# A change to a kernel

A Trainium2 kernel in Tile. Each change is traced through the code before it is run; then its result is given, and at the end why.

## The inputs

From the reference program:

~~~python
D_MODEL = 2048
BATCH = 1
SEQ = 256
DEPTH = 1
N_MIXERS = 3
HEAD_DIM = 64
N_HEADS = D_MODEL // HEAD_DIM
BRANCH = N_HEADS * HEAD_DIM
N_KV_A = N_HEADS // 8
KV_A = N_KV_A * HEAD_DIM
WINDOW = 128
BLOCK = 128
NORM_EPS = 1e-6
NEG = -1e30
A_COLS = BRANCH + 2 * KV_A + BRANCH
B_COLS = 4 * BRANCH
C_COLS = 4 * BRANCH + N_HEADS
HEAD_DIM_2 = 128
MOBA_HEADS = 8
MOBA_BLOCK = 256
MOBA_TOPK = 3
DSA_HEADS = 8
IDX_HEADS = 16
IDX_DIM = 64
DSA_TOPK_MAX = 256
D_FF = 4 * D_MODEL
ROPE_THETA = 10000.0
Q_CHUNK = 32
RMS_EPS = 1e-6
MOBA_W = MOBA_HEADS * HEAD_DIM_2
DSA_W = DSA_HEADS * HEAD_DIM_2
IN_SIZES = (3 * MOBA_W, 3 * DSA_W, IDX_HEADS * IDX_DIM, IDX_DIM, IDX_HEADS, D_MODEL, D_MODEL)
D_IN = 3 * MOBA_W + 3 * DSA_W + IDX_HEADS * IDX_DIM + IDX_DIM + IDX_HEADS + 2 * D_MODEL
_drawn_inputs = setup_inputs
def setup_inputs(seed=0):
    out = dict(first_inputs(seed))
    for name, value in second_inputs(seed + 1).items():
        if name != "x":
            out[name + "_2"] = value
    return out
def setup_inputs(seed=0):
    import zlib
    import numpy as np
    out = dict(_drawn_inputs(seed))
    spreads = {}
    factors = {'g_post': 2.715,
     'g_pre_mix_2': 2.948,
     'g_post_mix_2': 65.128,
     'g_pre_ffn_2': 69.134,
     'g_post_ffn_2': 120.921}
    for name, (base, spread) in spreads.items():
        noise = np.random.default_rng([zlib.crc32(name.encode()), seed]).standard_normal(out[name].shape)
        drawn = base * np.exp(spread * noise) if base else spread * noise
        out[name] = __import__('jax').numpy.asarray(drawn.astype(out[name].dtype))
    for name, factor in factors.items():
        out[name] = (out[name] * factor).astype(out[name].dtype)
    return out
~~~

## The kernel

This version passes the check below. Parts that the changes do not touch are left out, as marked.

~~~python
import contextlib
import math
import numpy as np
import concourse.bacc as bacc
import concourse.bass as bass
import concourse.tile as tile
from concourse import mybir
from concourse.bass_utils import run_bass_kernel_spmd
F32 = mybir.dt.float32
F32R = mybir.dt.float32r
AF = mybir.ActivationFunctionType
ALU = mybir.AluOpType
AX = mybir.AxisListType
PSUM = bass.MemoryType.PSUM
DRAM = bass.MemoryType.DRAM
T = 256
ADA_RATE = 0.32
GATE_RATE = 0.75
D = 2048
KT = D // 128
NEG = -1e30
SENT = -3e38
EPS = 1e-6
D_FF = 8192
FF_ROUND = 1024
N_ROUND = D_FF // FF_ROUND
SWA_SLOPES = [float(np.float32(2.0) ** np.float32(-8.0 * (i + 1) / 32)) for i in range(32)]
W2_UNITS = {"qi": [6144, 6656],
            "dsa": [(3072 + 512 * h, 4096 + 512 * h, 5120 + 512 * h) for h in range(2)],
            "moba": [(512 * h, 1024 + 512 * h, 2048 + 512 * h) for h in range(2)],
            "ga": [7248 + 512 * j for j in range(4)],
            "gb": [9296 + 512 * j for j in range(4)]}
def _build(nc, tc, I, OUT, top):
    def pool(es, name, bufs, **kw):
        return es.enter_context(tc.tile_pool(name=name, bufs=bufs, **kw))
    pc = pool(top, "pc", 1)
# ... lines 37 to 42 left out
    ptr = pool(top, "ptr", 3, space=PSUM)
    patt = pool(top, "patt", 1, space=PSUM)
    V, A, G, PE = nc.vector, nc.scalar, nc.gpsimd, nc.tensor
    def const(name, shape):
        t = pc.tile(shape, F32, name=name)
        nc.sync.dma_start(t, I[name])
        return t
    def bank(p, name):
        return p.tile([128, 512], F32, name=name)
    def half_tile(slot):
        return pht.tile([128, 2, 8, T], F32R, name=slot)
    def lhs(ht, hl, k, t):
        return ht[k // 8][:, hl, k % 8, t * 128:(t + 1) * 128]
    def split(src, shape, tag, pl):
        wh = pl.tile(shape, F32R, name="wh" + tag)
        wl = pl.tile(shape, F32R, name="wl" + tag)
        A.activation(wh, src, AF.Copy)
        V.tensor_tensor(wl, src, wh.bitcast(F32), op=ALU.subtract)
        return wh, wl
    def mm3(ps, ht, k, t, wh, wl, start, stop):
        PE.matmul(ps, lhs(ht, 0, k, t), wh, start=start, stop=False)
        PE.matmul(ps, lhs(ht, 0, k, t), wl, start=False, stop=False)
        PE.matmul(ps, lhs(ht, 1, k, t), wh, start=False, stop=stop)
    side, urgent = [], []
    def step(gens):
        while gens:
            try:
                next(gens[0])
                return
            except StopIteration:
                gens.pop(0)
    def drain(gens):
        while gens:
            step(gens)
    extra = []
    nsplit = [0]
    def split_pool():
        nsplit[0] += 1
        return extra[0] if extra and nsplit[0] % 9 >= 5 else psp
    def unit(w, u, ht, done, k0=0, nk=16, rate=0.0, lag=0, before=None, pace=0):
        ps = [bank(pacc, "acc") for _ in range(2)]
        parts = []
        due = 0.0
        nh = nk // 2
        def mms(t, n):
            wh, wl = parts[n]
            for kk in range(2):
                k = 2 * n + kk
                mm3(ps[t], ht, k0 + k, t, wh[:, kk], wl[:, kk], k == 0, k == nk - 1)
            if n == nh - 1:
                done(t, ps[t])
        for n in range(nh + lag):
            if n < nh:
                if n % 2 == 0:
                    if before:
                        before(n // 2)
                    rw = praw.tile([128, 4, 512], F32, name="rw")
                    src = w[u, n // 2].rearrange("p (k f) -> p k f", k=4)
                    if before and n == 0:
                        nc.sync.dma_start(rw[:, 0:2], src[:, 0:2])
                        nc.sync.dma_start(rw[:, 2:4], src[:, 2:4])
                    else:
                        nc.sync.dma_start(rw, src)
                parts.append(split(rw[:, 2 * (n % 2):2 * (n % 2) + 2], [128, 2, 512], "", split_pool()))
                mms(0, n)
            if n >= lag:
                mms(1, n - lag)
            for _ in range(pace):
                step(urgent)
            due += rate
            while due >= 1.0:
                step(side)
                due -= 1.0
    def evict_split(ht, k, t, src, n, scale=1.0):
        h = ht[k // 8]
        kk = k % 8
        oh = h[:, 0, kk:kk + n, t * 128:(t + 1) * 128]
        ol = h[:, 1, kk:kk + n, t * 128:(t + 1) * 128]
        A.activation(oh, src, AF.Copy, scale=scale)
        if scale == 1.0:
            V.tensor_tensor(ol, src, oh.bitcast(F32), op=ALU.subtract)
        else:
            V.scalar_tensor_tensor(ol, src, scale, oh.bitcast(F32), op0=ALU.mult, op1=ALU.subtract)
    def v3(ap, n=4):
        return ap.rearrange("p (k f) -> p k f", k=n)
    def to_operand(ht, k, t, nat, scale=1.0):
        tr = bank(ptr, "tr")
        for i in range(4):
            PE.transpose(tr[:, i * 128:(i + 1) * 128], nat[:, i * 128:(i + 1) * 128], ident)
        evict_split(ht, k, t, v3(tr), 4, scale)
    def rstd(ss, name):
        v = pst.tile([128, 1], F32, name=name + "v")
        r = pst.tile([128, 1], F32, name=name + "r")
        V.tensor_scalar(v, ss, 1.0 / D, EPS, op0=ALU.mult, op1=ALU.add)
        G.tensor_tensor(r, v, mhalf, op=ALU.pow)
        return r
    def scalar_of(src, c, name):
        o = pst.tile([128, 1], F32, name=name)
        V.tensor_scalar(o, src, c, None, op0=ALU.mult)
        return o
    mhalf = pc.tile([128, 1], F32, name="mhalf")
    V.memset(mhalf, -0.5)
    ones = pc.tile([128, 128], F32, name="ones")
    V.memset(ones, 1.0)
    gpre = const("gpre", [128, KT])
    P1 = contextlib.ExitStack()
    pada = pool(P1, "pada", 3)
    pa = pool(P1, "pa", 1)
    hA = [half_tile("A"), half_tile("B")]
    def load_xT(c):
        xr = pa.tile([128, 4, T], F32, name="xr", bufs=2)
        nc.sync.dma_start(xr, I["xT"][:, 4 * c:4 * c + 4])
        for i in range(4):
            k = 4 * c + i
            g = gpre[:, k:k + 1]
            oh = hA[k // 8][:, 0, k % 8]
            A.activation(oh, xr[:, i], AF.Copy, scale=g)
            V.scalar_tensor_tensor(hA[k // 8][:, 1, k % 8], xr[:, i], g, oh.bitcast(F32),
                                   op0=ALU.mult, op1=ALU.subtract)
    kv = [None, None]
    def keep(t, ps):
        kv[t] = ps
    unit(I["win1"], 0, hA, keep, before=load_xT)
    ident = const("ident", [128, 128])
    cT = const("cT", [128, KT])
    bT = const("bT", [128, 4, KT])
    gmixT = const("gmixT", [128, KT])
    gffnT = const("gffnT", [128, KT])
    distM = [const("dist0", [128, 128]), const("dist1", [128, 256])]
    causal = [const("caus0", [128, 128]), const("caus1", [128, 256])]
    sinkb = pc.tile([128, 32], F32, name="sinkb")
    nc.sync.dma_start(sinkb, I["sinks"][:].partition_broadcast(128))
    rope128 = const("rope128", [128, 2, 2, 64])
    rope64 = const("rope64", [128, 2, 2, 32])
    cs = pc.tile([128, KT], F32, name="cs")
    A.activation(cs, cT, AF.Tanh, scale=0.5)
    V.scalar_tensor_tensor(cs, cs, 1.0, cT, op0=ALU.add, op1=ALU.mult)
    V.tensor_scalar(cs, cs, 0.5, None, op0=ALU.mult)
    class AdaPool:
        def __init__(self, p):
            self.p = p
        def raw(self):
            return self.p.tile([128, 1024], F32, name="araw")
        def acc(self):
            return self.p.tile([128, 1024], F32, name="aacc", bufs=1)
        def row(self):
            return self.p.tile([128, 512], F32, name="arow", bufs=1)
    class AdaSlot:
        def __init__(self, slot):
            self.t = pht.tile([128, 4, 1024], F32, name=slot)
            self.n = 0
        def raw(self):
            self.n += 1
            return self.t[:, self.n % 3]
        def acc(self):
            return self.t[:, 3]
    ring = [AdaPool(pada)]
    def ada_sum(piece):
        acc = ring[0].acc()
        for k in range(KT):
            rw = ring[0].raw()
            nc.sync.dma_start(rw, I["wada"][piece, k])
            if k == 0:
                V.tensor_scalar(acc, rw, cs[:, k:k + 1], None, op0=ALU.mult)
            else:
                V.scalar_tensor_tensor(acc, rw, cs[:, k:k + 1], acc, op0=ALU.mult, op1=ALU.add)
            yield acc
    def ada_cols(first, p, out, which):
        for acc in ada_sum(first + p):
            yield
        ps = bank(ptr, "tr")
        for i in range(8):
            PE.matmul(ps[:, i:i + 1], acc[:, i * 128:(i + 1) * 128], ones[:, 0:1], start=True, stop=True)
        V.tensor_tensor(out[:, 8 * p:8 * p + 8], ps[:, 0:8], bT[:, which, 8 * p:8 * p + 8], op=ALU.add)
    def ada_rows(first, out, brow, grow):
        for p in range(2):
            for acc in ada_sum(first + p):
                yield
            for i in range(2):
                c0 = p * 1024 + i * 512
                br = ring[0].row()
                nc.sync.dma_start(br, brow[c0:c0 + 512].partition_broadcast(128))
                ps = bank(ptr, "tr")
                PE.matmul(ps, ones, acc[:, i * 512:(i + 1) * 512], start=True, stop=True)
                V.tensor_tensor(out[:, c0:c0 + 512], ps, br, op=ALU.add)
                gr = ring[0].row()
                nc.sync.dma_start(gr, grow[c0:c0 + 512].partition_broadcast(128))
                V.tensor_tensor(out[:, c0:c0 + 512], out[:, c0:c0 + 512], gr, op=ALU.mult)
    shT = [pc.tile([128, KT], F32, name=f"shT{i}") for i in range(2)]
    scT = [pc.tile([128, KT], F32, name=f"scT{i}") for i in range(2)]
    gains = [gmixT, gffnT]
    def ada_gain(i):
        V.scalar_tensor_tensor(scT[i], scT[i], 1.0, gains[i], op0=ALU.add, op1=ALU.mult)
        return
        yield
    side += [ada_cols(2, 0, scT[0], 1), ada_cols(2, 1, scT[0], 1), ada_gain(0), ada_cols(0, 0, shT[0], 0)]
    px = pool(P1, "px", 1)
    rr = []
    for t in range(2):
        ssx = pst.tile([128, 2], F32, name="ssx")
        for c in range(2):
            xs = px.tile([128, 1024], F32, name="xs")
            nc.sync.dma_start(xs, I["x"][t * 128:(t + 1) * 128, c * 1024:(c + 1) * 1024])
            A.activation(xs, xs, AF.Square, accum_out=ssx[:, c:c + 1])
        ss = pst.tile([128, 1], F32, name="ss")
        V.tensor_tensor(ss, ssx[:, 0:1], ssx[:, 1:2], op=ALU.add)
        r = rstd(ss, f"x{t}")
        rr.append((r, scalar_of(r, 0.125, f"xe{t}"), scalar_of(r, 0.5, f"xh{t}")))
    kTd = pa.tile([128, 4, T], F32, name="kTd")
    vn = pa.tile([128, 2, 256], F32, name="vn")
    for t in range(2):
        kn = pa.tile([128, 4, 2, 64], F32, name="kn")
# ... lines 255 to 257 left out
        tr = bank(ptr, "tr")
# ... lines 259 to 261 left out
    def swa_group(g, qTs, os):
        snk = sinkb[:, 8 * g:8 * g + 8]
        for t in range(2):
            nk = 128 * (t + 1)
            nb = t + 1
            mx = pst.tile([128, 8], F32, name="mx")
            den = pst.tile([128, 8], F32, name="den")
            es = pst.tile([128, 8], F32, name="es")
            po = bank(patt, "att")
            for hf in range(2):
                s = pa.tile([128, 4, 256], F32, name="s", bufs=2)
                sv = s[:, :, 0:nk]
                hs = slice(4 * hf, 4 * hf + 4)
                sps = [bank(ptr, "tr") for e in range(2)]
                for i in range(2):
                    for e in range(2):
                        PE.matmul(sps[e][:, i * nk:(i + 1) * nk], qTs[t][64 * e:64 * e + 64, 2 * hf + i],
                                  kTd[64 * e:64 * e + 64, g, 0:nk], start=True, stop=True)
                for i in range(2):
                    for e in range(2):
                        h = 2 * i + e
                        V.scalar_tensor_tensor(s[:, h, 0:nk], distM[t], -SWA_SLOPES[8 * g + 4 * hf + h],
                                               sps[e][:, i * nk:(i + 1) * nk], op0=ALU.mult, op1=ALU.add)
                yield
                V.tensor_reduce(mx[:, hs], sv, axis=AX.X, op=ALU.max)
                V.tensor_tensor(mx[:, hs], mx[:, hs], snk[:, hs], op=ALU.max)
                V.tensor_scalar(mx[:, hs], mx[:, hs], -1.0, None, op0=ALU.mult)
                for h in range(4):
                    hh = 4 * hf + h
                    A.activation(s[:, h, 0:nk], s[:, h, 0:nk], AF.Exp, bias=mx[:, hh:hh + 1],
                                 accum_out=den[:, hh:hh + 1])
                yield
                blocks = [(h, b) for h in range(4) for b in range(nb)]
                for b0 in range(0, len(blocks), 4):
                    tr = bank(ptr, "tr")
                    for i, (h, b) in enumerate(blocks[b0:b0 + 4]):
                        PE.transpose(tr[:, i * 128:(i + 1) * 128], s[:, h, b * 128:(b + 1) * 128], ident)
                    pT = pa.tile([128, 4, 128], F32, name="pT", bufs=2)
                    A.activation(pT, v3(tr), AF.Copy)
                    for i, (h, b) in enumerate(blocks[b0:b0 + 4]):
                        hh = 4 * hf + h
                        PE.matmul(po[:, hh * 64:(hh + 1) * 64], pT[:, i], vn[:, b, g * 64:(g + 1) * 64],
                                  start=b == 0, stop=b == nb - 1)
                    yield
            V.tensor_tensor(es, snk, mx, op=ALU.add)
            A.activation(es, es, AF.Exp)
            V.tensor_tensor(den, den, es, op=ALU.add)
            V.reciprocal(den, den)
            o = pa.tile([128, 512], F32, name="o", bufs=2)
            V.tensor_tensor(o.rearrange("p (h d) -> p h d", h=8), po.rearrange("p (h d) -> p h d", h=8),
                            den[:, :, None].to_broadcast([128, 8, 64]), op=ALU.mult)
            os.append(o)
            yield
    gA = [half_tile("C"), half_tile("D")]
    for g in range(4):
        qTs = [None, None]
        def q_done(t, ps):
            qn = pa.tile([128, 512], F32, name="qn", bufs=1)
            A.activation(qn, ps, AF.Copy, scale=rr[t][1])
            tr = bank(ptr, "tr")
            for p in range(4):
                PE.transpose(tr[:, p * 128:(p + 1) * 128], qn[:, p * 128:(p + 1) * 128], ident)
            qTs[t] = pa.tile([128, 4, 128], F32, name=f"qT{t}")
            A.activation(qTs[t], v3(tr), AF.Copy)
        unit(I["win1"], 1 + g, hA, q_done, rate=0.75)
        os = []
        urgent.append(swa_group(g, qTs, os))
        def z_done(t, ps):
            drain(urgent)
            tz = pa.tile([128, 512], F32, name="tz")
            A.activation(tz, ps, AF.Tanh, scale=rr[t][2])
            V.scalar_tensor_tensor(tz, tz, 1.0, os[t], op0=ALU.add, op1=ALU.mult)
            V.scalar_tensor_tensor(tz, ps, rr[t][2], tz, op0=ALU.mult, op1=ALU.mult)
            to_operand(gA, 4 * g, t, tz)
        unit(I["win1"], 5 + g, hA, z_done, rate=0.75, pace=2)
    drain(side)
    P1.close()
    def project_and_norm(es, w, ht, grow, xsrc, xdst, i, slots, first):
        with contextlib.ExitStack() as es:
            px = pool(es, "px", 1)
            yn = [px.tile([128, D], F32, name=f"yn{t}") for t in range(2)]
            ssy = [pst.tile([128, 4], F32, name=f"ssy{t}") for t in range(2)]
            out = [None, half_tile(slots[1])]
            if first:
                ring[0] = AdaSlot(slots[0])
                side.append(first)
            for j in range(4):
                if j == 3:
                    drain(side)
                    out[0] = half_tile(slots[0])
                    extra.append(spx)
                    nsplit[0] = -1
                def done(t, ps):
                    cc = slice(j * 512, (j + 1) * 512)
                    junk = pst.tile([128, 512], F32, name="junk", bufs=1)
                    A.activation(junk, ps, AF.Square, accum_out=ssy[t][:, j:j + 1])
                    if j == 3:
                        ss = pst.tile([128, 1], F32, name="ss")
                        V.tensor_reduce(ss, ssy[t], axis=AX.X, op=ALU.add)
                        r = rstd(ss, "y")
                    V.tensor_tensor(yn[t][:, cc], ps, grow[:, cc], op=ALU.mult)
                    if j == 3:
                        finish(t, r)
                def finish(t, r):
                    rows = slice(t * 128, (t + 1) * 128)
                    ss2 = pst.tile([128, 4], F32, name="ss2")
                    for c in range(4):
                        cc = slice(c * 512, (c + 1) * 512)
                        xp = px.tile([128, 512], F32, name="xp", bufs=4)
# ... lines 371 to 374 left out
                    ss = pst.tile([128, 1], F32, name="ss")
                    V.tensor_reduce(ss, ss2, axis=AX.X, op=ALU.add)
                    r = rstd(ss, "h")
                    dg = px.tile([128, 128], F32, name="diag")
                    A.activation(dg, ident, AF.Copy, scale=r)
                    for c in range(4):
# ... lines 381 to 383 left out
                        for k in range(4):
                            PE.matmul(tr[:, k * 128:(k + 1) * 128], xp[:, k * 128:(k + 1) * 128], dg,
                                      start=True, stop=True)
                        tmp = px.tile([128, 4, 128], F32, name="ntmp", bufs=1)
                        for k in range(4):
                            kk = 4 * c + k
                            src = tr[:, k * 128:(k + 1) * 128]
                            if k % 2:
                                V.tensor_scalar(tmp[:, k], src, scT[i][:, kk:kk + 1], shT[i][:, kk:kk + 1],
                                                op0=ALU.mult, op1=ALU.add)
                            else:
                                A.activation(tmp[:, k], src, AF.Identity, scale=scT[i][:, kk:kk + 1],
                                             bias=shT[i][:, kk:kk + 1])
                        evict_split(out, 4 * c, t, tmp, 4)
                xps = []
                unit(w, j, ht, done, lag=LAG if j == 3 else 0, rate=0.67 if first and j < 3 else 0.0)
        return out
    xsave = pdr.tile([T, D], F32, name="xsave")
    LAG = 7
    PX = contextlib.ExitStack()
    spx = pool(PX, "spx", 4, side="right")
    with contextlib.ExitStack() as P2:
        p2 = pool(P2, "p2", 1)
        grow = p2.tile([128, D], F32, name="gpost")
        nc.sync.dma_start(grow, I["gpost"][:].partition_broadcast(128))
        hT = project_and_norm(P2, I["wout1"], gA, grow, I["x"], xsave, 0, "AB", ada_cols(0, 1, shT[0], 0))
    def rope(pl, ps, t, tab, nh, half):
        c = tab[:, t, 0][:, None, :]
        sn = tab[:, t, 1][:, None, :]
        fa = pl.tile([128, 512], F32, name="ra", bufs=1)
        fb = pl.tile([128, 512], F32, name="rb", bufs=1)
        n = nh * 2 * half
        a = fa[:, 0:n].rearrange("p (h e d) -> p h e d", h=nh, e=2)
        b = fb[:, 0:n].rearrange("p (h e d) -> p h e d", h=nh, e=2)
        src = ps.rearrange("p (h e d) -> p h e d", h=nh, e=2)
        sh = [128, nh, half]
        for e in range(2):
            V.tensor_tensor(a[:, :, e], src[:, :, e], c.to_broadcast(sh), op=ALU.mult)
            V.tensor_tensor(b[:, :, e], src[:, :, 1 - e], sn.to_broadcast(sh), op=ALU.mult)
        V.tensor_tensor(a[:, :, 0], a[:, :, 0], b[:, :, 0], op=ALU.subtract)
        V.tensor_tensor(a[:, :, 1], a[:, :, 1], b[:, :, 1], op=ALU.add)
        return fa[:, 0:n]
    def transposed(out, nat):
        tr = bank(ptr, "tr")
        for p in range(4):
            PE.transpose(tr[:, p * 128:(p + 1) * 128], nat[:, p * 128:(p + 1) * 128], ident)
        A.activation(out, v3(tr), AF.Copy)
    def index_unit(j, lag):
        def done(t, ps):
            transposed(qiT[:, 4 * j:4 * j + 4, t * 128:(t + 1) * 128], rope(prp, ps, t, rope64, 8, 32))
        unit(I["win2"], j, hT, done, lag=lag)
    qiT = pht.tile([128, 8, T], F32, name="C")
    with contextlib.ExitStack() as PR:
# ... lines 437 to 441 left out
    PA = contextlib.ExitStack()
    ptz = pool(PA, "ptz", 2, side="right")
    ring[0] = AdaPool(pool(PA, "pada3", 3, side="right"))
    side += [ada_cols(8, 0, scT[1], 3), ada_cols(8, 1, scT[1], 3)]
    with contextlib.ExitStack() as P3a:
        prp = pool(P3a, "prp3", 1)
        pi = prp
        index_unit(1, 0)
        rw = praw.tile([128, KT, 80], F32, name="rw")
        nc.sync.dma_start(rw, I["wki"])
        ps = bank(pacc, "acc")
        for g in range(2):
            wkh, wkl = split(rw[:, 8 * g:8 * g + 8], [128, 8, 80], "", psp)
            for kk in range(8):
                k = 8 * g + kk
                xh, xl = (hT[g][:, e, kk] for e in range(2))
                PE.matmul(ps[0:80, 0:T], wkh[:, kk], xh, start=k == 0, stop=False)
                PE.matmul(ps[0:80, 0:T], wkh[:, kk], xl, start=False, stop=False)
                PE.matmul(ps[0:80, 0:T], wkl[:, kk], xh, start=False, stop=k == KT - 1)
        kw = pi.tile([80, T], F32, name="kw")
        A.activation(kw, ps[0:80, 0:T], AF.Copy)
        kiT = pi.tile([128, T], F32, name="kiT")
        wi = []
        for t in range(2):
# ... lines 466 to 468 left out
            kid = pi.tile([128, 2, 64], F32, name="kid")
            V.tensor_copy(kid, nat[:, None, :].to_broadcast([128, 2, 64]))
            w = pi.tile([128, 16], F32, name=f"wi{t}")
# ... lines 472 to 476 left out
        def index_mask(t):
            nk = 128 * (t + 1)
            hpb = 512 // nk
            sc = pi.tile([128, nk], F32, name=f"sc{t}")
            m = pi.tile([128, nk], F32, name=f"dm{t}")
            dmask.append(m)
            for b in range(8 // hpb):
# ... lines 484 to 489 left out
                for e in range(2):
                    rl = pi.tile([128, 512], F32, name="rl", bufs=2)
# ... lines 492 to 501 left out
            for i in range(8):
                m8 = pst.tile([128, 8], F32, name="m8")
# ... lines 504 to 511 left out
        SC = 128.0 ** -0.5
        pb = pool(P3a, "pb", 1)
        oT = [None, half_tile("D")]
        def attend(mask, qT, kT, vv, kt0):
            for t in range(2):
                nk = 128 * (t + 1)
                hpb = 512 // nk
                s = pb.tile([128, 4, 256], F32, name="s", bufs=2)
                sv = s[:, :, 0:nk]
                mx = pst.tile([128, 4], F32, name="mx4")
                den = pst.tile([128, 4], F32, name="den4")
# ... lines 523 to 544 left out
                for b0 in range(0, len(blocks), 4):
# ... lines 546 to 548 left out
                    pT = pb.tile([128, 4, 128], F32, name="pT", bufs=2)
# ... lines 550 to 557 left out
        def qkv(mask, us, kt0, rate):
            got = {}
            def done(n):
                def f(t, ps):
                    if t == 0:
                        if n == "q" and attending:
                            drain(urgent)
                        shape = [128, 2, 512] if n == "v" else [128, 4, T]
                        got[n] = pb.tile(shape, F32, name=n + "T", bufs=1 + (n == "k"))
                    if n == "v":
                        A.activation(got[n][:, t], ps, AF.Copy)
                    else:
                        transposed(got[n][:, :, t * 128:(t + 1) * 128], rope(prp, ps, t, rope128, 4, 64))
                return f
# ... lines 572 to 579 left out
        for hf in range(2):
            qkv(causal, [8 + 3 * hf + i for i in range(3)], 4 * hf, ADA_RATE)
        drain(side)
        def gate(u, rate, pace=0):
            th = [None, None]
            def done(t, ps):
                th[t] = ptz.tile([128, 512], F32, name=f"th{t}")
                A.activation(th[t], ps, AF.Tanh, scale=0.5)
            unit(I["win2"], u, hT, done, rate=rate, pace=pace)
            return th
        th = gate(14, 0.0, 2)
        drain(urgent)
    pgg = pool(P3, "pgg", 1)
    with contextlib.ExitStack() as P3b:
        pm = pool(P3b, "pm", 1)
        mix = [pm.tile([128, D], F32, name=f"mix{t}") for t in range(2)]
        gg1 = pgg.tile([128, D], F32, name="gg1")
        side.append(ada_rows(4, gg1, I["bgt1"], I["gpmix"]))
        side += [ada_cols(6, 0, shT[1], 2), ada_cols(6, 1, shT[1], 2), ada_gain(1)]
        for j in range(4):
            if j:
                th = gate(14 + j, GATE_RATE)
            unit(I["wmo"], j, oT,
                 lambda t, ps: V.scalar_tensor_tensor(mix[t][:, j * 512:(j + 1) * 512], th[t], 1.0, ps,
                                                      op0=ALU.add, op1=ALU.mult), 0, 8, rate=GATE_RATE)
        mT = [half_tile("C"), None]
        def dsa_out(j, th):
            def done(t, ps):
                m = mix[t][:, j * 512:(j + 1) * 512]
                V.scalar_tensor_tensor(th[t], th[t], 1.0, ps, op0=ALU.add, op1=ALU.mult)
                V.tensor_tensor(m, m, th[t], op=ALU.add)
                to_operand(mT, 4 * j, t, m, 0.5)
            unit(I["wdo"], j, oT, done, 8, 8, rate=GATE_RATE)
        for j in range(2):
            dsa_out(j, gate(18 + j, GATE_RATE))
        ths = [gate(20, GATE_RATE), gate(21, GATE_RATE)]
        mT[1] = half_tile("A")
        for j in range(2, 4):
            dsa_out(j, ths[j - 2])
        drain(side)
    PA.close()
    xsave2 = pdr.tile([T, D], F32, name="xsave2")
    PX = contextlib.ExitStack()
    spx = pool(PX, "spx4", 4, side="right")
    hF = project_and_norm(P3, I["wo"], mT, gg1, xsave, xsave2, 1, "BD", None)
    def ff1_unit(fT, r, j, lag, rate):
        def done(t, ps):
            rl = pft.tile([128, 512], F32, name="rl")
            A.activation(rl, ps, AF.Relu)
            V.scalar_tensor_tensor(rl, ps, 0.0, rl, op0=ALU.max, op1=ALU.mult)
            to_operand(fT, 4 * j, t, rl)
        unit(I["wf1"], 2 * r + j, hF, done, rate=rate, lag=lag)
    fT0 = [half_tile("A")]
    with contextlib.ExitStack() as PF:
# ... lines 634 to 638 left out
    with contextlib.ExitStack() as P5:
        pf = pool(P5, "pf", 1)
        pft = pool(P5, "pft", 2)
        ring[0] = AdaPool(pool(P5, "pada5", 3))
        gg2 = pf.tile([128, D], F32, name="gg2")
        side.append(ada_rows(10, gg2, I["bgt2"], I["gpffn"]))
        facc = [pf.tile([128, D], F32, name=f"facc{t}") for t in range(2)]
        xn = [pf.tile([128, D], F32, name=f"xf{t}") for t in range(2)]
        ssf = [pst.tile([128, 4], F32, name=f"ssf{t}") for t in range(2)]
        def ff1(r):
            fT = [half_tile("AC"[r % 2])] if r else fT0
            for j in range(r == 0, 2):
                ff1_unit(fT, r, j, 0, 0.5)
            return fT
        def ff2(r, fT):
            for j in range(4):
                def done(t, ps):
                    o = facc[t][:, j * 512:(j + 1) * 512]
                    if r == 0:
                        V.tensor_copy(o, ps)
                    else:
                        V.tensor_tensor(o, ps, o, op=ALU.add)
                    if r < N_ROUND - 1:
                        return
                    junk = pst.tile([128, 512], F32, name="junk", bufs=1)
                    A.activation(junk, o, AF.Square, accum_out=ssf[t][:, j:j + 1])
                    if j == 3:
                        ss = pst.tile([128, 1], F32, name="ss")
                        V.tensor_reduce(ss, ssf[t], axis=AX.X, op=ALU.add)
                        rs = rstd(ss, "y")
                    V.tensor_tensor(o, o, gg2[:, j * 512:(j + 1) * 512], op=ALU.mult)
                    if j == 3:
                        output(t, rs)
                unit(I["wf2"], 4 * r + j, fT, done, 0, 8, rate=0.5, lag=3 if r == N_ROUND - 1 and j == 3 else 0)
        def output(t, r):
            for c in range(4):
                cc = slice(c * 512, (c + 1) * 512)
                V.scalar_tensor_tensor(xn[t][:, cc], facc[t][:, cc], r, xn[t][:, cc], op0=ALU.mult, op1=ALU.add)
                nc.sync.dma_start(OUT[t * 128:(t + 1) * 128, cc], xn[t][:, cc])
# ... lines 678 to 685 left out
        ff2(N_ROUND - 1, prev)
def _tiles(w, cols):
    k = w.shape[0]
    out = np.empty((len(cols), k // 512, 128, 2048), np.float32)
    for u, c in enumerate(cols):
        out[u] = w[:, c:c + 512].reshape(k // 512, 4, 128, 512).transpose(0, 2, 1, 3).reshape(k // 512, 128, 2048)
    return out
def _columns(v, n=KT):
    return np.ascontiguousarray(v.reshape(n, 128).T)
def _layout(x, g_pre, g_post, w_in_a, w_out_a, sinks_a, c_2, w_ada_2, b_ada_2, g_pre_mix_2, g_post_mix_2,
            w_in_2, w_moba_out_2, w_dsa_out_2, w_o_2, g_pre_ffn_2, g_post_ffn_2, w_ff1_2, w_ff2_2):
    f = np.float32
    every = list(range(0, D, 512))
    a = {}
    xs = np.asarray(x)[0]
    a["x"] = np.ascontiguousarray(xs)
    a["xT"] = np.ascontiguousarray(xs.T.reshape(KT, 128, T).transpose(1, 0, 2))
    a["gpre"] = _columns(g_pre[0])
    a["gpost"] = g_post[0]
    a["win1"] = _tiles(w_in_a[0], [2048] + every + [2560 + c for c in every])
    a["wout1"] = _tiles(w_out_a[0], every)
    a["sinks"] = sinks_a[0]
    a["cT"] = _columns(c_2[0])
    wada = w_ada_2[0].reshape(KT, 128, 12, 1024)
    a["wada"] = np.ascontiguousarray(wada.transpose(2, 0, 1, 3))
    b = b_ada_2[0].reshape(6, D)
    a["bT"] = np.ascontiguousarray(np.stack([_columns(b[i]) for i in (0, 1, 3, 4)], axis=1))
    a["bgt1"] = b[2]
    a["bgt2"] = b[5]
    a["gmixT"] = _columns(g_pre_mix_2[0])
    a["gffnT"] = _columns(g_pre_ffn_2[0])
    a["gpmix"] = g_post_mix_2[0]
    a["gpffn"] = g_post_ffn_2[0]
    w2 = w_in_2[0]
    cols = list(W2_UNITS["qi"])
    for n in ("dsa", "moba"):
        for u in W2_UNITS[n]:
            cols += list(u)
    cols += W2_UNITS["ga"] + W2_UNITS["gb"]
    a["win2"] = _tiles(w2, cols)
    a["wki"] = np.ascontiguousarray(w2[:, 7168:7248].reshape(KT, 128, 80).transpose(1, 0, 2))
    a["wmo"] = _tiles(w_moba_out_2[0], every)
    a["wdo"] = _tiles(w_dsa_out_2[0], every)
    a["wo"] = _tiles(w_o_2[0], every)
    a["wf1"] = _tiles(w_ff1_2[0], list(range(0, D_FF, 512)))
    w = w_ff2_2[0]
    a["wf2"] = np.concatenate([_tiles(w[r * FF_ROUND:(r + 1) * FF_ROUND], every) for r in range(N_ROUND)])
    a["ident"] = np.eye(128, dtype=f)
    qi = np.arange(128)[:, None]
    kj = np.arange(256)[None, :]
    d1 = (qi + 128 - kj).astype(f)
    bad = f(1e33)
    d1 = np.where((d1 >= 0) & (d1 < 128), d1, bad)
    a["dist1"] = d1.astype(f)
    a["dist0"] = np.ascontiguousarray(d1[:, 128:]).astype(f)
    a["caus0"] = np.where(kj[:, :128] <= qi, 0.0, NEG).astype(f)
    a["caus1"] = np.where(kj <= qi + 128, 0.0, NEG).astype(f)
    for dim in (128, 64):
        half = dim // 2
        inv = np.power(f(10000.0), -np.arange(half, dtype=f) / f(half)).astype(f)
        ang = np.arange(T, dtype=f)[:, None] * inv[None, :]
        tab = np.stack([np.cos(ang), np.sin(ang)], axis=1).astype(f)
        a[f"rope{dim}"] = np.ascontiguousarray(tab.reshape(2, 128, 2, half).transpose(1, 0, 2, 3))
    return {n: np.ascontiguousarray(v) for n, v in a.items()}
_USED = ["x", "g_pre", "g_post", "w_in_a", "w_out_a", "sinks_a", "c_2", "w_ada_2", "b_ada_2", "g_pre_mix_2",
         "g_post_mix_2", "w_in_2", "w_moba_out_2", "w_dsa_out_2", "w_o_2", "g_pre_ffn_2", "g_post_ffn_2",
         "w_ff1_2", "w_ff2_2"]
def kernel(**inputs):
    a = _layout(**{n: np.asarray(inputs[n]) for n in _USED})
    nc = bacc.Bacc("TRN2", target_bir_lowering=False, num_devices=1)
    arrays, I = {}, {}
    for n, v in a.items():
        arrays["in_" + n] = v
        I[n] = nc.dram_tensor("in_" + n, v.shape, mybir.dt.from_np(v.dtype), kind="ExternalInput").ap()
    out = nc.dram_tensor("out_0", (T, D), F32, kind="ExternalOutput").ap()
# ... lines 761 to 766 left out
~~~

## The check

Each version is built for the chip and then run in the instruction-level simulator with its race detector on. The run must end, and the outputs must be finite and agree with the reference within bounds. A version can fail by a data race, a semaphore race, a deadlock, NaN or inf, wrong values, a read of memory that it has not written, or a refusal by the build. The simulator fills memory that was never written with NaN and refuses most reads of bytes that still belong to an earlier tile. Tile gives a tile its slot at its first write; tiles of one tag take their slots in the order in which the code first writes them, while other ready work may be reordered; a deadlock over slots is found when the kernel is built.

## Change 1, to the kernel above

~~~diff
--- before.py
+++ after.py
@@ -14,6 +14,7 @@
 PSUM = bass.MemoryType.PSUM
 DRAM = bass.MemoryType.DRAM
 T = 256
+ADA1_RATE = 0.86
 ADA_RATE = 0.32
 GATE_RATE = 0.75
 D = 2048
@@ -63,7 +64,7 @@
         PE.matmul(ps, lhs(ht, 0, k, t), wh, start=start, stop=False)
         PE.matmul(ps, lhs(ht, 0, k, t), wl, start=False, stop=False)
         PE.matmul(ps, lhs(ht, 1, k, t), wh, start=False, stop=stop)
-    side, urgent = [], []
+    side, urgent, later = [], [], []
     def step(gens):
         while gens:
             try:
@@ -71,6 +72,9 @@
                 return
             except StopIteration:
                 gens.pop(0)
+    def flush():
+        while later:
+            later.pop(0)()
     def drain(gens):
         while gens:
             step(gens)
@@ -92,21 +96,24 @@
             if n == nh - 1:
                 done(t, ps[t])
         for n in range(nh + lag):
+            due_now, later[:] = later[:], []
             if n < nh:
+                use = before(n) if before else None
                 if n % 2 == 0:
-                    if before:
-                        before(n // 2)
                     rw = praw.tile([128, 4, 512], F32, name="rw")
                     src = w[u, n // 2].rearrange("p (k f) -> p k f", k=4)
-                    if before and n == 0:
-                        nc.sync.dma_start(rw[:, 0:2], src[:, 0:2])
-                        nc.sync.dma_start(rw[:, 2:4], src[:, 2:4])
-                    else:
+                    if not before:
                         nc.sync.dma_start(rw, src)
-                parts.append(split(rw[:, 2 * (n % 2):2 * (n % 2) + 2], [128, 2, 512], "", split_pool()))
+                hh = slice(2 * (n % 2), 2 * (n % 2) + 2)
+                if before:
+                    nc.sync.dma_start(rw[:, hh], src[:, hh])
+                    use()
+                parts.append(split(rw[:, hh], [128, 2, 512], "", split_pool()))
                 mms(0, n)
             if n >= lag:
                 mms(1, n - lag)
+            for f in due_now:
+                f()
             for _ in range(pace):
                 step(urgent)
             due += rate
@@ -144,36 +151,42 @@
     V.memset(mhalf, -0.5)
     ones = pc.tile([128, 128], F32, name="ones")
     V.memset(ones, 1.0)
+    warm = pc.tile([128, 1], F32, name="warm")
+    A.activation(warm, ones[:, 0:1], AF.Tanh)
     gpre = const("gpre", [128, KT])
     P1 = contextlib.ExitStack()
     pada = pool(P1, "pada", 3)
     pa = pool(P1, "pa", 1)
     hA = [half_tile("A"), half_tile("B")]
-    def load_xT(c):
-        xr = pa.tile([128, 4, T], F32, name="xr", bufs=2)
-        nc.sync.dma_start(xr, I["xT"][:, 4 * c:4 * c + 4])
-        for i in range(4):
-            k = 4 * c + i
-            g = gpre[:, k:k + 1]
-            oh = hA[k // 8][:, 0, k % 8]
-            A.activation(oh, xr[:, i], AF.Copy, scale=g)
-            V.scalar_tensor_tensor(hA[k // 8][:, 1, k % 8], xr[:, i], g, oh.bitcast(F32),
-                                   op0=ALU.mult, op1=ALU.subtract)
+    def load_xT(n):
+        xr = pa.tile([128, 2, T], F32, name="xr", bufs=4)
+        nc.sync.dma_start(xr, I["xT"][:, 2 * n:2 * n + 2])
+        def use():
+            for i in range(2):
+                k = 2 * n + i
+                g = gpre[:, k:k + 1]
+                oh = hA[k // 8][:, 0, k % 8]
+                A.activation(oh, xr[:, i], AF.Copy, scale=g)
+                V.scalar_tensor_tensor(hA[k // 8][:, 1, k % 8], xr[:, i], g, oh.bitcast(F32),
+                                       op0=ALU.mult, op1=ALU.subtract)
+        return use
     kv = [None, None]
     def keep(t, ps):
         kv[t] = ps
     unit(I["win1"], 0, hA, keep, before=load_xT)
-    ident = const("ident", [128, 128])
-    cT = const("cT", [128, KT])
-    bT = const("bT", [128, 4, KT])
-    gmixT = const("gmixT", [128, KT])
-    gffnT = const("gffnT", [128, KT])
-    distM = [const("dist0", [128, 128]), const("dist1", [128, 256])]
-    causal = [const("caus0", [128, 128]), const("caus1", [128, 256])]
+    first = const("first", [128, 624])
+    second = pc.tile([128, 768], F32, name="second")
+    ident = first[:, 0:128]
+    distM = [first[:, 128:256], first[:, 256:512]]
+    cT = first[:, 512:528]
+    bT = first[:, 528:592].rearrange("p (i k) -> p i k", i=4)
+    gmixT = first[:, 592:608]
+    gffnT = first[:, 608:624]
+    causal = [second[:, 0:128], second[:, 128:384]]
+    rope128 = second[:, 384:640].rearrange("p (t e d) -> p t e d", t=2, e=2)
+    rope64 = second[:, 640:768].rearrange("p (t e d) -> p t e d", t=2, e=2)
     sinkb = pc.tile([128, 32], F32, name="sinkb")
     nc.sync.dma_start(sinkb, I["sinks"][:].partition_broadcast(128))
-    rope128 = const("rope128", [128, 2, 2, 64])
-    rope64 = const("rope64", [128, 2, 2, 32])
     cs = pc.tile([128, KT], F32, name="cs")
     A.activation(cs, cT, AF.Tanh, scale=0.5)
     V.scalar_tensor_tensor(cs, cs, 1.0, cT, op0=ALU.add, op1=ALU.mult)
@@ -323,17 +336,17 @@
                 PE.transpose(tr[:, p * 128:(p + 1) * 128], qn[:, p * 128:(p + 1) * 128], ident)
             qTs[t] = pa.tile([128, 4, 128], F32, name=f"qT{t}")
             A.activation(qTs[t], v3(tr), AF.Copy)
-        unit(I["win1"], 1 + g, hA, q_done, rate=0.75)
+        unit(I["win1"], 1 + g, hA, q_done, rate=ADA1_RATE if g else 0.0)
         os = []
         urgent.append(swa_group(g, qTs, os))
         def z_done(t, ps):
             drain(urgent)
-            tz = pa.tile([128, 512], F32, name="tz")
+            tz = pa.tile([128, 512], F32, name="tz", bufs=2)
             A.activation(tz, ps, AF.Tanh, scale=rr[t][2])
             V.scalar_tensor_tensor(tz, tz, 1.0, os[t], op0=ALU.add, op1=ALU.mult)
             V.scalar_tensor_tensor(tz, ps, rr[t][2], tz, op0=ALU.mult, op1=ALU.mult)
-            to_operand(gA, 4 * g, t, tz)
-        unit(I["win1"], 5 + g, hA, z_done, rate=0.75, pace=2)
+            later.append(lambda: to_operand(gA, 4 * g, t, tz))
+        unit(I["win1"], 5 + g, hA, z_done, rate=ADA1_RATE, pace=2)
     drain(side)
     P1.close()
     def project_and_norm(es, w, ht, grow, xsrc, xdst, i, slots, first):
@@ -398,6 +411,7 @@
                 xps = []
                 unit(w, j, ht, done, lag=LAG if j == 3 else 0, rate=0.67 if first and j < 3 else 0.0)
         return out
+    nc.sync.dma_start(second, I["second"])
     xsave = pdr.tile([T, D], F32, name="xsave")
     LAG = 7
     PX = contextlib.ExitStack()
@@ -608,7 +622,7 @@
                 m = mix[t][:, j * 512:(j + 1) * 512]
                 V.scalar_tensor_tensor(th[t], th[t], 1.0, ps, op0=ALU.add, op1=ALU.mult)
                 V.tensor_tensor(m, m, th[t], op=ALU.add)
-                to_operand(mT, 4 * j, t, m, 0.5)
+                later.append(lambda: to_operand(mT, 4 * j, t, m, 0.5))
             unit(I["wdo"], j, oT, done, 8, 8, rate=GATE_RATE)
         for j in range(2):
             dsa_out(j, gate(18 + j, GATE_RATE))
@@ -627,7 +641,7 @@
             rl = pft.tile([128, 512], F32, name="rl")
             A.activation(rl, ps, AF.Relu)
             V.scalar_tensor_tensor(rl, ps, 0.0, rl, op0=ALU.max, op1=ALU.mult)
-            to_operand(fT, 4 * j, t, rl)
+            later.append(lambda: to_operand(fT, 4 * j, t, rl))
         unit(I["wf1"], 2 * r + j, hF, done, rate=rate, lag=lag)
     fT0 = [half_tile("A")]
     with contextlib.ExitStack() as PF:
@@ -705,15 +719,12 @@
     a["win1"] = _tiles(w_in_a[0], [2048] + every + [2560 + c for c in every])
     a["wout1"] = _tiles(w_out_a[0], every)
     a["sinks"] = sinks_a[0]
-    a["cT"] = _columns(c_2[0])
     wada = w_ada_2[0].reshape(KT, 128, 12, 1024)
     a["wada"] = np.ascontiguousarray(wada.transpose(2, 0, 1, 3))
     b = b_ada_2[0].reshape(6, D)
-    a["bT"] = np.ascontiguousarray(np.stack([_columns(b[i]) for i in (0, 1, 3, 4)], axis=1))
+    bT = [_columns(b[i]) for i in (0, 1, 3, 4)]
     a["bgt1"] = b[2]
     a["bgt2"] = b[5]
-    a["gmixT"] = _columns(g_pre_mix_2[0])
-    a["gffnT"] = _columns(g_pre_ffn_2[0])
     a["gpmix"] = g_post_mix_2[0]
     a["gpffn"] = g_post_ffn_2[0]
     w2 = w_in_2[0]
@@ -730,22 +741,22 @@
     a["wf1"] = _tiles(w_ff1_2[0], list(range(0, D_FF, 512)))
     w = w_ff2_2[0]
     a["wf2"] = np.concatenate([_tiles(w[r * FF_ROUND:(r + 1) * FF_ROUND], every) for r in range(N_ROUND)])
-    a["ident"] = np.eye(128, dtype=f)
     qi = np.arange(128)[:, None]
     kj = np.arange(256)[None, :]
     d1 = (qi + 128 - kj).astype(f)
     bad = f(1e33)
     d1 = np.where((d1 >= 0) & (d1 < 128), d1, bad)
-    a["dist1"] = d1.astype(f)
-    a["dist0"] = np.ascontiguousarray(d1[:, 128:]).astype(f)
-    a["caus0"] = np.where(kj[:, :128] <= qi, 0.0, NEG).astype(f)
-    a["caus1"] = np.where(kj <= qi + 128, 0.0, NEG).astype(f)
+    d1 = d1.astype(f)
+    a["first"] = np.concatenate([np.eye(128, dtype=f), d1[:, 128:], d1, _columns(c_2[0])] + bT +
+                                [_columns(g_pre_mix_2[0]), _columns(g_pre_ffn_2[0])], axis=1)
+    second = [np.where(kj[:, :128] <= qi, 0.0, NEG).astype(f), np.where(kj <= qi + 128, 0.0, NEG).astype(f)]
     for dim in (128, 64):
         half = dim // 2
         inv = np.power(f(10000.0), -np.arange(half, dtype=f) / f(half)).astype(f)
         ang = np.arange(T, dtype=f)[:, None] * inv[None, :]
         tab = np.stack([np.cos(ang), np.sin(ang)], axis=1).astype(f)
-        a[f"rope{dim}"] = np.ascontiguousarray(tab.reshape(2, 128, 2, half).transpose(1, 0, 2, 3))
+        second.append(tab.reshape(2, 128, 2, half).transpose(1, 0, 2, 3).reshape(128, 4 * half))
+    a["second"] = np.concatenate(second, axis=1)
     return {n: np.ascontiguousarray(v) for n, v in a.items()}
 _USED = ["x", "g_pre", "g_post", "w_in_a", "w_out_a", "sinks_a", "c_2", "w_ada_2", "b_ada_2", "g_pre_mix_2",
          "g_post_mix_2", "w_in_2", "w_moba_out_2", "w_dsa_out_2", "w_o_2", "g_pre_ffn_2", "g_post_ffn_2",
~~~

### Trace

**Step 1. The hunks.**
1. New constant `ADA1_RATE = 0.86`.
2. New Python list `later`.
3. New `flush()`, which runs and empties `later`.
4. `unit`: each trip takes `due_now` from `later` at its top and runs it after the trip's matmuls. `before` is called every trip and returns `use`. With `before`, `rw` is loaded in halves.
5. New tile `warm`. Tag `xr` becomes `[128, 2, T]`, `bufs=4`. The constants become slices of `first` `[128, 624]` and `second` `[128, 768]`.
6. SWA loop: new rates, `tz` gets `bufs=2`, `to_operand(gA, ...)` is deferred.
7. DMA of `second`, placed after `P1.close()`.
8. `dsa_out`: `to_operand(mT, ...)` is deferred.
9. `ff1_unit`: `to_operand(fT, ...)` is deferred.
10. and 11. `_layout` packs `first` and `second`.

**Step 2. Packing.** `first`: ident 0:128, `d1[:, 128:]` 128:256, `d1` 256:512, cT 512:528, four bT blocks 528:592, gmix 592:608, gffn 608:624. Every kernel slice matches. `second`: caus0 0:128, caus1 128:384, rope128 4·64 = 256 columns at 384:640, rope64 4·32 = 128 columns at 640:768. The reshape order (t, e, d) equals `"p (t e d) -> p t e d"`. The printed readers of `second` (`rope`, `qkv(causal, ...)`) come after its DMA. `first` is loaded after the first `unit`, whose printed lines use none of its slices. The layout closes.

**Step 3. `warm`.** It is a ScalarE Tanh from the SBUF slice `ones[:, 0:1]`, written by the `V.memset` just above, into an SBUF tile. The operands are legal and `warm` is never read.

**Step 4. First unit with `before`.** nk = 16, nh = 8, lag = 0.
- n = 0: `xr` gets xT 0:2, a new `rw` gets half 0:2, `use()` writes k = 0, 1 of `hA`, and `mms` reads k = 0, 1.
- n = 3: the same `rw` as n = 2, `src = w[u, 1]`, half 2:4, k = 6, 7.
- n = 7: xT 14:16, k = 14, 15 in `hA[1]`.

Each k is written in the trip that reads it. Tag `xr` stays at 4 × 2048 B = 2 × 4096 B.

**Step 5. Side-step count.** An `ada_cols` generator takes 16 yields, and its closing call rolls over into the next one. The three queued generators need 48 steps plus one. At 0.86 × 8 = 6.88, with `due` reset per unit, each unit gives 6 steps. Seven units give 42. `drain(side)` finishes the rest before `P1.close()`, so `scT[0]` and `shT[0]` stay complete.

**Step 6. When deferred calls run.** `done` fires at n = nh − 1 inside `mms`, after that trip's `due_now, later[:] = later[:], []`. With lag = 0 this is the last trip. Both lambdas (t = 0, 1) therefore stay in `later` until trip n = 0 of the next `unit`, and they run after `mms(0, 0)` and `mms(1, 0)`. The diff defines `flush` but adds no call to it. The left-out lines come from the passing version, which had no `flush`, and no hunk touches them, so nothing calls it.

**Step 7. Which `g` does the lambda see?** `lambda: to_operand(gA, 4 * g, t, tz)` closes over `t` and `tz` of `z_done`, which are per call. `g` is a local of `_build`, rebound by `for g in range(4)`, and it is read when the lambda runs.
- Lambdas of g = 0 run in trip 0 of `unit(I["win1"], 1 + g, ...)` with g = 1, so k = 4. They write `gA[0][:, :, 4:8]`.
- Lambdas of g = 1 run with g = 2, so k = 8: `gA[1][:, :, 0:4]`.
- Lambdas of g = 2 run with g = 3, so k = 12: `gA[1][:, :, 4:8]`.
- Lambdas of g = 3 run after the loop with g still 3, so k = 12 again.

`evict_split` is the only writer of `gA`. Columns k = 0..3, `gA[0][:, :, 0:4]`, are never written for either t. Groups 0 and 1 land one block too high, and group 2 is overwritten.

**Step 8. Who reads `gA[0][:, :, 0:4]`?** `project_and_norm(P2, I["wout1"], gA, ...)` calls `unit(w, 0, ht, ...)`. Trip n = 0 runs `mm3(ps[t], ht, 0, ...)` with `lhs` = `gA[0][:, 0, 0, 0:128]`. `gA[0]` is `half_tile("C")`, which holds a slot since its write at kk 4:8. It is the first printed tile of tag "C", and its bytes at kk 0:4 were never written under this name. The pool `pht` is created in left-out lines 37 to 42. Those bytes are either untouched or left by another tile. In both cases this matmul reads memory that `gA[0]` never received, on every schedule.

**Step 9. `tz` past `P1.close()`.** The two lambdas of g = 3 are still pending at `drain(side)`, which touches only `side`, and at `P1.close()`. They run in trip 0 of the `wout1` unit and trace `PE.transpose` reads of `tz`, a tile of the closed pool `pa`. How the builder treats an access to a tile of a closed pool, the Trainium skill does not say. If it accepts the access, these reads follow the matmuls of step 8 in program order. If it refuses, the build stops first. Inside the loop `bufs=2` holds both `tz` tiles until trip 0 of the next q unit, before the next `z_done` allocates, so that ring has no slot cycle.

**Step 10. `dsa_out`.** `j`, `t` and `m` are locals of `dsa_out` and `done`, so they bind correctly. Lambdas of j = 1 run in `gate(20)`, with k = 4 in `mT[0]`. Lambdas of j = 2 run after `mT[1]` is assigned. Lambdas of j = 3 are pending when `P3b` closes `pm`, and they read `mix` in the first unit of the second `project_and_norm`. They write k = 12..15 at trip 0, ahead of the reads at n = 6, 7, but they repeat the closed-pool access of step 9.

**Step 11. `ff1_unit`.** `j`, `fT` and `rl` bind per call, and `pft` has two buffers for t = 0, 1. For j = 1 the writes of k = 4..7 come at trip 0 of the next unit. An `ff2` unit reads k = 4, 5 at n = 2, which is later. The order of `ff1` and `ff2` (lines 678 to 685) and the `PF` scope (634 to 638) are left out and are not judged.

**Step 12. Space.** `tz` adds 2048 B per partition and `warm` one padded slot. The packed constants total 1392 columns, the same as before. The full sum cannot be formed without the pools in lines 37 to 42.

**Step 13. Weighing.** The certain fault is the late-bound `g`: `gA[0][:, :, 0:4]` has no writer, and the first matmul of the `wout1` projection reads it on every schedule. NaN or wrong outputs would only come after that read. The reads of `tz` and `mix` after their pools close could bring a build refusal earlier, but that depends on builder behaviour that the printed lines do not show. If those reads reach the simulator, they come later in program order. The forecast is a failure by a read of unwritten memory at that first matmul on `gA[0]`.

Verdict before the run: it reads memory that it has not written, or goes out of bounds (chance of passing: 2 in 100).

### Result

The version read memory that it had not written, or went out of bounds.

~~~text
RuntimeError: Attempt to read data for sbuf tensor C_357 (id: 68) accessed memory that's uninitialized
~~~

## Trying a fix

Steps 7 and 8 found this: `C_357` is `gA[0]`, `half_tile("C")`, read at k = 0..3, which no lambda writes. The repair must bind `g` when deferring; it also flushes `later` before its tiles' pools close (steps 9, 10 and, likely, `PF`).

~~~diff
--- before.py
+++ after.py
@@ -346,7 +346,8 @@
             V.scalar_tensor_tensor(tz, tz, 1.0, os[t], op0=ALU.add, op1=ALU.mult)
             V.scalar_tensor_tensor(tz, ps, rr[t][2], tz, op0=ALU.mult, op1=ALU.mult)
-            later.append(lambda: to_operand(gA, 4 * g, t, tz))
+            later.append(lambda g=g: to_operand(gA, 4 * g, t, tz))
         unit(I["win1"], 5 + g, hA, z_done, rate=ADA1_RATE, pace=2)
     drain(side)
+    flush()
     P1.close()
     def project_and_norm(es, w, ht, grow, xsrc, xdst, i, slots, first):
@@ -632,4 +633,5 @@
             dsa_out(j, ths[j - 2])
         drain(side)
+        flush()
     PA.close()
     xsave2 = pdr.tile([T, D], F32, name="xsave2")
@@ -644,4 +646,6 @@
             later.append(lambda: to_operand(fT, 4 * j, t, rl))
         unit(I["wf1"], 2 * r + j, hF, done, rate=rate, lag=lag)
+        if r + j == 0:
+            flush()
     fT0 = [half_tile("A")]
     with contextlib.ExitStack() as PF:
~~~

With `g=g`, the four groups write k = 0..15 of `gA` once each. The flushes trace the last reads of `tz` and `mix` inside their pools, and the first feed-forward unit's reads of `rl` likely inside `PF`. No tile is added. The remaining risk is the left-out code: another scope that closes with a pending lambda, or a fault that the first read hid. A pass is likely. Chance of passing: 88 in 100.

The patched version passed the check.

It was not run on a chip. `g=g` cures the fault and keeps the deferral. Each `flush()` traces its pending lambdas before the next `unit`, so those few calls no longer come after that unit's first matmuls. None of the three was tested alone, so their need is not proven, and the one in `ff1_unit` rests on the left-out `PF` scope.

## Why change 1 failed

The deciding rule is Python's: a closure reads a free variable when it runs, while a default argument such as `g=g` is evaluated when the lambda is made. Before the change `to_operand` ran inside `z_done`, while `g` was still current.

A chip would be harmed too (not run): the projection would multiply whatever bytes lie at k = 0..3, use groups 0 and 1 in the wrong blocks, and lose group 2.

The trace in hindsight. Step 7 decided it, and step 8 named the read. The counts hold: 42 of 49 side steps, 1392 columns.

Step 5 is false in one clause, "`scT[0]` and `shT[0]` stay complete". At `P1.close()`, `shT[0]` holds columns 0:8 only. Columns 8:16 come from `ada_cols(0, 1, shT[0], 0)` in `project_and_norm`.

The doubt of steps 9 and 10 is settled for the build: the first run reached the simulator, so the build accepted the deferred reads of `tz` and `mix` after their pools close. The patched version flushes before both pools close.

To carry over. When a change defers a call into a lambda or a queue, look up the scope of every name in it. Evaluate each free variable, loop variables included, at the moment the call runs, and each default argument at the moment the lambda is made. Then list the operand blocks written and compare them with the blocks that later matmuls read.
